# A change to a kernel

A Trainium2 kernel in raw Bass. Each change is traced through the code before it is run; then its result is given, and at the end why.

## The inputs

From the reference program:

~~~python
D_MODEL = 1024
BATCH = 1
SEQ = 512
DEPTH = 1
DEC_BATCH = 8
DEC_SEQ = 4
PAST_LEN = 4096
PAGE_SIZE = 128
HEAD_DIM = 64
Q_BLOCK = 128
NSA_HEADS = 8
NSA_KV_GROUPS = 2
NSA_HPG = NSA_HEADS // NSA_KV_GROUPS
CMP_LEN = 32
CMP_STRIDE = 16
CMP_HIDDEN = 2 * HEAD_DIM
SLC_LEN = 64
SLC_TOPN = 16
SLC_Q_BLOCK = 64
NSA_WIN = 512
FORCE_BONUS = 1.0e4
RWKV_HEADS = 8
RWKV_W = RWKV_HEADS * HEAD_DIM
R_DECAY = 64
R_ICLR = 64
R_GATE = 128
SHIFT_W = 3 * RWKV_W + R_DECAY + R_ICLR + R_GATE
GN_EPS = 64e-5
DIL_CONFIGS = ((128, 1), (512, 4), (2048, 16))
DIL_HPG = 4
DIL_HEADS = DIL_HPG * len(DIL_CONFIGS)
DIL_W = DIL_HEADS * HEAD_DIM
FF_HIDDEN = -(-8 * D_MODEL // (3 * 256)) * 256
NSA_Q = NSA_HEADS * HEAD_DIM
NSA_KV = 2 * NSA_KV_GROUPS * HEAD_DIM
NSA_GATE = 3 * NSA_HEADS
IN_SPLITS = (NSA_Q, NSA_KV, NSA_KV, NSA_KV, NSA_GATE, SHIFT_W, DIL_W, DIL_W, DIL_W, 3 * D_MODEL)
IN_W = sum(IN_SPLITS)
DEEPNORM_ALPHA = (2 * DEPTH) ** 0.25
DEEPNORM_BETA = (8 * DEPTH) ** -0.25
~~~

The reference program's inputs, by name, type and shape:

~~~text
x_prompt: float32 [1, 512, 1024]
x_sample: float32 [8, 4, 1024]
cache_nsa_cmp: float32 [1, 320, 2, 2, 128, 64]
cache_nsa_slc: float32 [1, 320, 2, 2, 128, 64]
cache_nsa_win: float32 [1, 8, 2, 2, 512, 64]
state_rwkv: float32 [1, 8, 8, 64, 64]
state_rwkv_shift: float32 [1, 8, 1, 1792]
cache_dil0: float32 [1, 8, 2, 4, 128, 64]
cache_dil1: float32 [1, 8, 2, 4, 512, 64]
cache_dil2: float32 [1, 8, 2, 4, 2048, 64]
page_table: int32 [8, 32]
c_prompt: float32 [1, 1024]
c_sample: float32 [8, 1024]
w_ada: float32 [1, 1024, 6144]
b_ada: float32 [1, 6144]
w_in: float32 [1, 1024, 8472]
phi_w1: float32 [1, 2, 32, 64, 128]
phi_pe: float32 [1, 2, 32, 64]
phi_w2: float32 [1, 2, 128, 64]
rw_mu: float32 [1, 1792]
rw_w0: float32 [1, 512]
rw_w2: float32 [1, 64, 512]
rw_a0: float32 [1, 512]
rw_a2: float32 [1, 64, 512]
rw_g2: float32 [1, 128, 512]
rw_kk: float32 [1, 512]
rw_ka: float32 [1, 512]
rw_rk: float32 [1, 8, 64]
rw_gn_g: float32 [1, 512]
rw_gn_b: float32 [1, 512]
w_br_a: float32 [1, 512, 1024]
w_br_b: float32 [1, 512, 1024]
w_br_c: float32 [1, 256, 1024]
w_o: float32 [1, 1024, 1024]
ln1_g: float32 [1, 1024]
ln1_b: float32 [1, 1024]
ln2_g: float32 [1, 1024]
ln2_b: float32 [1, 1024]
w_ffn1: float32 [1, 1024, 5632]
w_ffn2: float32 [1, 2816, 1024]
~~~

## The kernel

This version passes the check below. Parts that the changes do not touch are left out, as marked.

~~~python
import math
from contextlib import ExitStack
import numpy as np
import concourse.bass as bass
from concourse import mybir
P = 128
D = 1024
KD = D // P
SEQ = 512
DB, DT = 8, 4
NS = DB * DT
NT = SEQ + NS
HN = NT // 2
HD = 64
# ... lines 15 to 17 left out
GRP = 2
HPG = 4
# ... lines 20 to 24 left out
BIG = 1e30
DIL = ((128, 1), (512, 4), (2048, 16))
NC_P = (SEQ - 32) // 16 + 1
NC_S = (PAST + DT - 32) // 16 + 1
NBLK = PAST // 64 + 1
# ... lines 30 to 37 left out
AX = mybir.AxisListType.X
# ... lines 39 to 64 left out
def slopes(n):
    return [2.0 ** (-8.0 * (i + 1) / n) for i in range(n)]
class Chain:
    def __init__(self, eng, sem):
        self.eng, self.sem, self.n = eng, sem, 0
# ... lines 70 to 73 left out
def sem_maker(nc, ctx, phase):
# ... lines 75 to 78 left out
    def make(name):
        held.append(nc.alloc_semaphore(f"{phase}_{name}"))
# ... lines 81 to 84 left out
    return lambda name, shape, dt=F32: ctx.enter_context(nc.sbuf_tensor(f"{phase}_{name}", shape, dt))
def ps_maker(nc, ctx, phase):
    return lambda name, shape: ctx.enter_context(nc.psum_tensor(f"{phase}_{name}", shape, F32))
def conditioning(nc, a, m):
    with ExitStack() as ctx:
        sem, sb, ps = (f(nc, ctx, "ada") for f in (sem_maker, sb_maker, ps_maker))
# ... lines 91 to 95 left out
        wada = sb("wada", [P, 4, ADA_W])
# ... lines 97 to 185 left out
ADA_W = 2048
# ... lines 187 to 224 left out
    heads = [[next(p), i, p] for i, p in enumerate(programs)]
    while heads:
        first = min(heads, key=lambda x: (x[0], x[1]))
# ... lines 228 to 240 left out
        sem, sb, ps = (f(nc, ctx, "inp") for f in (sem_maker, sb_maker, ps_maker))
        self.nc, self.a, self.m = nc, a, m
        groups = [g for n in self.ORDER for g in GROUPS if TILE0[n] <= g[2] < TILE0[n] + TILES[n]]
        self.tiles = [(c + j * P, t0 + j, min(P, w - j * P)) for c, w, t0 in groups for j in range(-(-w // P))]
# ... lines 245 to 250 left out
        self.wh, self.wl = sb("wh", [P, 2, KD, P], F32R), sb("wl", [P, 2, KD, P], F32R)
# ... lines 252 to 264 left out
        self.ch = sem("ch")
    def at(self, n, k=0.0):
# ... lines 267 to 300 left out
        elif n in self.gates:
# ... lines 302 to 317 left out
        ident, acc, o = self.m["ident"], self.acc, self.o
# ... lines 319 to 418 left out
    for g, (win, _) in enumerate(DIL):
# ... lines 420 to 432 left out
        for g, (win, _) in enumerate(DIL):
# ... lines 434 to 442 left out
    for name, w, heads, rows, cut in (("dil2", 2048, 8, 1, 28), ("dil1", 512, 8, 4, 4), ("win", 512, 4, 4, 4), ("dil0", 128, 8, 16, 1)):
# ... lines 444 to 451 left out
    first, last = 15, len(proj.tiles) - 2
# ... lines 453 to 463 left out
CH = 64
# ... lines 465 to 472 left out
class Mixer:
    def __init__(self, nc, a, m, ctx, proj):
        sem, sb, ps = (f(nc, ctx, "rw") for f in (sem_maker, sb_maker, ps_maker))
# ... lines 476 to 493 left out
        self.S = sb("S", [P, 4, HD])
# ... lines 495 to 502 left out
        self.B, self.C, self.D = ps("B", [P, 2, 512]), ps("C", [P, 2, 512]), ps("D", [P, 512])
        self.uses = 0
        self.pach, self.sach, self.nach = (sem(n) for n in ("pach", "sach", "nach"))
        self.consts, self.sht, self.ch, self.free = (sem(n) for n in ("consts", "sht", "ch", "free"))
        self.pbl, self.mixed, self.squashed, self.lora, self.lorad, self.squares, self.summed, self.rooted = (
            sem(n) for n in ("pbl", "mixed", "squashed", "lora", "lorad", "squares", "summed", "rooted"))
        self.bonused, self.bsum, self.cumd, self.exps, self.final, self.turned, self.tkept = (
            sem(n) for n in ("bonused", "bsum", "cumd", "exps", "final", "turned", "tkept"))
# ... lines 511 to 513 left out
        self.s0, self.x1, self.x1k, self.osp, self.ok, self.u, self.uk, self.sd, self.sk, self.od, self.oadd, self.cch = (
            sem(n) for n in ("s0", "x1", "x1k", "osp", "ok", "u", "uk", "sd", "sk", "od", "oadd", "cch"))
        self.mean, self.cen, self.var, self.std, self.gated, self.normed, self.nch, self.back, self.fin, self.fink = (
            sem(n) for n in ("mean", "cen", "var", "std", "gated", "normed", "nch", "back", "fin", "fink"))
    at = staticmethod(lambda h: (slice((h % 2) * 64, (h % 2) * 64 + 64), h // 2))
# ... lines 519 to 737 left out
        pos, at = self.pos, self.at
        half = (slice(0, CH), slice(CH, P))
# ... lines 740 to 837 left out
        pos, at, C, S = self.pos, self.at, self.C, self.S
# ... lines 839 to 891 left out
        nc, C = self.nc, self.C
# ... lines 893 to 907 left out
    def state_vector(self, dve):
        C, S = self.C, self.S
# ... lines 910 to 992 left out
class SampleRecurrence:
    HR = HD // 2
    HH = HR // 2
    def __init__(self, nc, a, m, ot, sem, sb):
        self.a, self.out, self.ot = a, m["sample_state_out"], ot
        self.S = sb("sS", [P, self.HR, HD])
        self.tmp = sb("stmp", [P, self.HH, HD])[:, :, :]
        self.qs = sb("sq_", [P, DT, 6, HD])
        self.q = [self.qs[:, t] for t in range(DT)]
        self.vs = sb("vs", [P, DT, self.HR])
        self.sa = sb("sa", [P, self.HR])
        self.o = sb("o", [P, DT, self.HR])
        self.loaded, self.ch, self.done, self.back = (sem(s) for s in ("sloaded", "sch", "sdone", "sback"))
    def load(self, sp, part):
        st, HR = self.a["state_rwkv"][0].rearrange("b h i j -> (b h) i j"), self.HR
# ... lines 1008 to 1015 left out
    def vector(self, dve, start, pace):
# ... lines 1017 to 1020 left out
        for t in range(DT):
            r, d, k, kk, b = (self.q[t][:, j, :] for j in range(5))
            for i in range(2):
                at = start + pace * (2 * t + i)
                half = slice(i * self.HH, (i + 1) * self.HH)
# ... lines 1026 to 1060 left out
        sem, sb = (f(nc, ctx, "rws") for f in (sem_maker, sb_maker))
# ... lines 1062 to 1083 left out
class Compression:
    NSEQ = DB + 1
    NR = 6
    def __init__(self, nc, a, m, ctx):
        sem, sb, ps = (f(nc, ctx, "cmp") for f in (sem_maker, sb_maker, ps_maker))
# ... lines 1089 to 1104 left out
        first = sb("R", [P, 4, 2, 1024])
# ... lines 1106 to 1114 left out
        self.pT = ps("pT", [P, 4, 512])
# ... lines 1116 to 1151 left out
    def tensor(self, pe):
        m, pT, pH, pK, hid, w2 = self.m, self.pT, self.pH, self.pK, self.hid, self.w2
# ... lines 1154 to 1232 left out
    def scalar(self, act):
# ... lines 1234 to 1243 left out
        for w in range(len(self.steps)):
# ... lines 1245 to 1254 left out
            nc.scalar.activation(self.hid[:, w % 2, 0:nw], self.pH[:, w % 2, 0:nw], ACT.Gelu_apprx_tanh,
                                 bias=self.hc[:, c // 2:c // 2 + 1]).then_inc(self.act, 1)
    def vector(self, dve):
        m, pt = self.m, self.pt
        ch = Chain(dve, self.ix)
# ... lines 1260 to 1290 left out
                k = dve.tensor_copy(m["kcT"][gp, s, 0:NC_S], x[gp, 0:NC_S])
                if self.joint(i):
                    k = dve.tensor_copy(m["kcT"][gp, DB, 0:NC_P], x[gp, 257:257 + NC_P])
# ... lines 1294 to 1296 left out
                    k = dve.tensor_copy(m["vc"][0:n, s, h, gp], x[0:n, h * HD:(h + 1) * HD])
                if self.joint(i):
                    k = dve.tensor_copy(m["vc"][0:NC_P, DB, 0, gp], x[0:NC_P, 2 * HD:3 * HD])
# ... lines 1300 to 1313 left out
class Dilated:
    NK = 129
    PIECE = 43
    NB = 3
    def __init__(self, nc, a, m, ctx, cmp):
        sem, sb = (f(nc, ctx, "sdi") for f in (sem_maker, sb_maker))
# ... lines 1320 to 1322 left out
        self.qt = sb("qt", [NS, 768])
        self.q = sb("q", [P, 3, HD])
        self.bias = sb("bias", [P, 3, self.NK])
        self.s = sb("s", [P, 3, self.NK])
        self.st = sb("st", [P, 4, 3])
        self.tot = sb("tot", [P, 2])
        self.o = sb("o", [P, 3, 3, HD])
        self.oo = sb("oo", [P, HD])
        self.fl, self.qtr, self.qk, self.qst, self.loaded, self.sx, self.ex, self.ch, self.fin, self.ft, self.used = (
            sem(n) for n in ("fl", "qtr", "qk", "qst", "loaded", "sx", "ex", "ch", "fin", "ft", "used"))
        self.here = [sem(f"kv{i}") for i in range(self.NB)]
        keys = [[(g, 0, p) for p in range(3)] for g in range(3)]
# ... lines 1335 to 1363 left out
    def sync(self, sp):
# ... lines 1365 to 1367 left out
        sp.dma_start(self.bias[:, :, :], a["c_dbias"]).then_inc(self.loaded, 16)
        self.load(sp, 0)
        sp.wait_ge(self.qk, 2)
        sp.dma_start(a["QC"], self.qt[:, :]).then_inc(self.qst, 16)
        sp.wait_ge(self.qst, 16)
        for h in range(4):
            sp.dma_start(self.q[NS * h:NS * (h + 1), :, :],
                         a["QC"].rearrange("q (g h d) -> q g h d", g=3, h=4)[:, :, h, :]).then_inc(self.loaded, 16)
        for i in range(1, len(self.order)):
            if i >= self.NB:
                sp.wait_ge(self.used, i - self.NB + 1)
# ... lines 1379 to 1384 stand in the diff
            sp.dma_start(x["qA"][g * HD:(g + 1) * HD, :, :],
                         a["PT"][t + g * 256:t + (g + 1) * 256, 0:SEQ].rearrange("(n d) t -> d n t", d=HD)).then_inc(m["queries_in"], 16)
        sp.dma_start(x["distc"], a["c_distc"].rearrange("n p k -> p n k")).then_inc(m["keys_in"], 16)
        sp.wait_ge(self.used, last + 1)
        for i, (name, col) in enumerate((("kvs", "slc"), ("kvw", "win"))):
            t = TILE0[name] * P
            sp.dma_start(x["kA"][:, i, :], a["PT"][t:t + P, 0:SEQ]).then_inc(m["keys_in"], 16)
            c = TM_COL[col] + P
            sp.dma_start(x["vA"][:, i, :, :], a["TM"][0:SEQ, c:c + P].rearrange("(k p) c -> p k c", p=P)).then_inc(m["keys_in"], 16)
        sp.wait_ge(self.used, last + 2)
        sp.dma_start(x["dist"], a["c_dist"].rearrange("n p k -> p n k")).then_inc(m["keys_in"], 16)
    def at(self, i, k):
        return 0.5 + 1.8 * i + k
    def tensor(self, pe):
# ... lines 1399 to 1408 left out
        pe.wait_ge(cmp.ok, len(cmp.steps))
        pe.transpose(cmp.pK[0:HD, 0, 0:P], self.oo[:, :], m["ident"][:, :]).then_inc(self.ft, 1)
    def scalar(self, act):
        nc, s, st = self.nc, self.s, self.st
        for g in range(3):
            yield self.at(self.order.index((g, 0, 2)), 1.7)
            act.wait_ge(self.sx, g + 1)
            nc.scalar.activation(s[:, g, :], s[:, g, :], ACT.Exp, bias=st[:, 0, g:g + 1], accum_out=st[:, 1, g:g + 1]).then_inc(self.ex, 1)
        yield self.at(len(self.order), -0.2)
        act.wait_ge(self.sx, 4)
# ... lines 1419 to 1426 stand in the diff
        c = Chain(dve, self.ch)
        yield -2
        dve.wait_ge(self.qtr, 1)
        dve.tensor_scalar(qt[:, 0:512], cmp.pH[0:NS, 1, :], HD ** -0.5, None, ALU.mult).then_inc(self.qk, 1)
        dve.tensor_scalar(qt[:, 512:768], cmp.pK[0:NS, 1, 0:256], HD ** -0.5, None, ALU.mult).then_inc(self.qk, 1)
        n = self.PIECE
        for i, (g, v, p) in enumerate(self.order):
            x = self.kv[:, i % self.NB]
            r = slice(p * n, (p + 1) * n)
# ... lines 1436 to 1439 left out
            if v == 0:
# ... lines 1441 to 1444 left out
                if p == 2:
                    yield self.at(i, 1.6)
                    c(dve.tensor_tensor(s[:, g, :], s[:, g, :], self.bias[:, g, :], ALU.add))
                    dve.tensor_reduce(st[:, 0, g:g + 1], s[:, g, :], AX, ALU.max, negate=True).then_inc(self.sx, 1)
            else:
                dve.wait_ge(self.ex, g + 1)
# ... lines 1451 to 1455 left out
        dve.tensor_reduce(tot[:, 0:1], st[:, 0, :], AX, ALU.min).then_inc(self.sx, 1)
# ... lines 1457 to 1459 left out
        dve.wait_ge(self.ex, 4)
# ... lines 1461 to 1466 left out
        dve.scalar_tensor_tensor(oo[:, :], o[:, 2, 0, :], st[:, 2, 2:3], oo[:, :], ALU.mult, ALU.add).then_inc(self.fin, 1)
# ... lines 1468 to 1471 left out
            dve.tensor_copy(m["ocT"][r, h // 2, SEQ:NT], cmp.pK[0:HD, 0, NS * h:NS * (h + 1)])
# ... lines 1473 to 1552 left out
def merge(nc, a, m):
    BR = (("w_br_a", "oaT", 4), ("w_br_b", "obT", 4), ("w_br_c", "ocT", 2))
    NB = 10
    with ExitStack() as ctx:
        sem, sb, ps = (f(nc, ctx, "mrg") for f in (sem_maker, sb_maker, ps_maker))
        w = sb("w", [P, 3, NB, P])
        wh, wl = sb("wh", [P, 2, NB, P], F32R), sb("wl", [P, 2, NB, P], F32R)
# ... lines 1560 to 1565 left out
        xloaded, xhigh, xlow, whigh, wlow, sig, done, used, ch, out, oused, merged = (
# ... lines 1567 to 1576 left out
        with nc.Block() as block:
# ... lines 1578 to 1610 left out
            def _(act):
                def weights(i):
                    act.wait_ge(loaded[i % 3], arrived(i))
                    if i >= 2:
                        act.wait_ge(done if i < KD + 2 else out, 3 * (i - 1) if i < KD + 2 else i - KD - 1)
                    nc.scalar.activation(wh[:, i % 2, 0:chunks(i)], w[:, i % 3, 0:chunks(i)], ACT.Copy).then_inc(whigh, 1)
# ... lines 1617 to 1662 left out
            def _(dve):
                c = Chain(dve, ch)
                def weights(i):
                    dve.wait_ge(whigh, i + 1)
                    split_low(dve, wl[:, i % 2, 0:chunks(i)], w[:, i % 3, 0:chunks(i)], wh[:, i % 2, 0:chunks(i)]).then_inc(wlow, 1)
# ... lines 1668 to 1706 left out
def feed_forward(nc, a, m):
# ... lines 1708 to 1712 left out
    with ExitStack() as ctx:
        sem, sb, ps = (f(nc, ctx, "ffn") for f in (sem_maker, sb_maker, ps_maker))
        fh, fl = sb("fh", [P, NF, NT], F32R), sb("fl", [P, NF, NT], F32R)
        w, wh, wl = m["fw"], m["fwh"], m["fwl"]
# ... lines 1717 to 1720 left out
        hsplit, whigh, wsplit, done, sd, used, used2, ch = (sem(s) for s in ("hsplit", "whigh", "wsplit", "done", "sd", "used", "used2", "ch"))
# ... lines 1722 to 1736 left out
        with nc.Block() as block:
# ... lines 1738 to 1791 left out
            def _(act):
                def shift(k):
# ... lines 1794 to 1799 left out
                    nc.scalar.activation(tmps[k % 3][:, 0:SEQ], m["xT"][:, k, 0:SEQ], ACT.Identity,
                                         bias=m["modT"][:, 3 * KD + k, 0:1], scale=m["modT"][:, 4 * KD + k, 0:1]).then_inc(shifted, 1)
# ... lines 1802 to 1805 left out
                def weights(i):
                    nk = PIECES[i][3]
                    act.wait_ge(loaded[i % 3], 16 * (i // 3))
                    act.wait_ge(done, i - 2)
                    nc.scalar.activation(wh[:, i % 3, 0:nk], w[:, i % 3, 0:nk], ACT.Copy).then_inc(whigh, 1)
# ... lines 1811 to 1836 left out
            def _(dve):
# ... lines 1838 to 1840 left out
                def scale(k):
# ... lines 1842 to 1862 left out
                def split(i):
                    nk = PIECES[i][3]
                    dve.wait_ge(whigh, i - 2)
                    split_low(dve, wl[:, i % 3, 0:nk], w[:, i % 3, 0:nk], wh[:, i % 3, 0:nk]).then_inc(wsplit, 1)
# ... lines 1867 to 1888 left out
                for j, (t, h) in enumerate(work):
                    if j % 2 == 0:
                        dve.wait_ge(turned, j + 1)
                        dve.tensor_copy(ys[j][0:rows(t), :], banks[0:rows(t), j % 8, :]).then_inc(kept[0], 1)
# ... lines 1893 to 1996 stand in the diff
                            pe.wait_ge(mread, 1)
                        pe.wait_ge(wl[l % 4], 16 * (l // 4 + 1))
                        modulation_step(pe, pM[:, :], m["cT"], wada[:, l % 4, :], l % KD).then_inc(mstep, 1)
                    if i in turn_at:
# ... lines 2001 to 2109 stand in the diff
                        dve.wait_ge(mturned, n + 1)
                        c(modulation_rows(dve, m, pM[:, :], (2 + 2 * n) * KD))
                        if n:
                            c(dve.tensor_scalar(m["modT"][:, 4 * KD:5 * KD, :], m["modT"][:, 4 * KD:5 * KD, :], 1.0, None, ALU.add))
                        dve.sem_inc(mread, 1)
# ... lines 2115 to 2131 stand in the diff
    HALVES = ((0, 33), (33, NBLK))
    with ExitStack() as ctx:
        sem, sb, ps = (f(nc, ctx, "sna") for f in (sem_maker, sb_maker, ps_maker))
        K = sb("K", [P, 6, 2048])
        V = sb("V", [P, 6, 2048])
        KT = sb("KT", [P, 8, 512])
        qd = sb("qd", [P, 2, HPG, NS])
        QD = sb("QD", [P, DB, 32])
        QX = sb("QX", [P, DB, 2, GRP, 32])
# ... lines 2141 to 2152 left out
        score = sb("score", [P, 2, NBLK])
# ... lines 2154 to 2172 left out
        at = NBLK * NBLK + 33 * NBLK
# ... lines 2174 to 2178 left out
        pS = ps("pS", [P, 2, 512])
# ... lines 2180 to 2182 left out
        pO = ps("pO", [P, 512])
        lq_, lc, ln_, lt, lv, zero, built, kt, kk, su, sx, new, nadd = (sem(x) for x in (
# ... lines 2185 to 2188 left out
        mx, ex, tr, tk, pv, od, nt, nk, fin, ft, ch = (sem(x) for x in ("mx", "ex", "tr", "tk", "pv", "od", "nt", "nk", "fin", "ft", "ch"))
# ... lines 2190 to 2202 left out
        with nc.Block() as block:
# ... lines 2204 to 2234 left out
            def _(pool):
# ... lines 2236 to 2242 left out
                def keys(item):
                    if item in (4, 5):
                        pool.wait_ge(kt, 4 * (item - 3))
                    elif item >= 6:
                        pool.wait_ge(kt, last_turn(item - 6))
                    gather(K[:, slot_of(item)], 0, item, kg[slot_of(item)])
                def values(j):
                    dst, done, _ = value_home(j)
                    if j < 4:
                        pool.wait_ge(rk, 2)
                    elif j < 6:
                        pool.wait_ge(wpv, 2)
                    elif j < 8:
                        pool.wait_ge(kt, last_turn(j + 4))
                    elif j < 12:
                        pool.wait_ge(pv, 4)
                    elif j < 14:
                        pool.wait_ge(pv, 8)
                    else:
                        pool.wait_ge(kt, last_turn(j - 2))
                    gather(dst, 2, j, done)
# ... lines 2264 to 2283 left out
            def output(copy, i):
                f, g, n = i // 8, i // 4 % 2, i % 4
                r = slice((n % 2) * HD, (n % 2) * HD + HD)
                src = pK[g * HD:(g + 1) * HD, f, 0:P].rearrange("p (b g q n) -> p g n b q", b=4, g=2, q=DT)[:, g, n]
                copy(m["oaT"][r, 2 * g + n // 2, SEQ + 16 * f:SEQ + 16 * f + 16].rearrange("p (b q) -> p b q", q=DT), src)
            @block.tensor
            def _(pe):
                ident = m["ident"]
                def turn(k):
# ... lines 2293 to 2296 left out
                    else:
                        item = (k - 8) // 16 * 4 + b
# ... lines 2299 to 2315 left out
                def units():
# ... lines 2317 to 2392 left out
                def selected():
# ... lines 2394 to 2404 left out
                    def values(f, t):
                        n = 8 * f + t
                        pe.wait_ge(tk, n + 1)
                        if t == 0:
                            pe.wait_ge(wod if f == 0 else od, 2 if f == 0 else 1)
                        h, lq = t // 4, t % 4
                        homes = [value_home(8 * f + 4 * h + b) for b in range(4)]
                        for _, done, count in homes:
                            pe.wait_ge(done, count)
                        for j in range(4):
                            l = 4 * lq + 2 * (j % 2) + j // 2
                            for b in range(4):
                                v = homes[b][0].rearrange("p (g x) -> p g x", g=GRP)[:, :, l * HD:(l + 1) * HD]
                                i = pe.matmul(pO[32 * b:32 * b + 32, 256 + f * P:256 + (f + 1) * P], pp[:, n % 2, j * P + 32 * b:j * P + 32 * b + 32], v,
                                              start=(t == 0 and j == 0), stop=False)
                        i.then_inc(pv, 1)
# ... lines 2421 to 2444 left out
            def _(act):
                def units():
# ... lines 2447 to 2498 left out
            def _(dve):
                c = Chain(dve, ch)
                def first():
# ... lines 2502 to 2591 left out
                def selected():
                    late = []
                    for j in range(16):
# ... lines 2595 to 2601 left out
                        dve.sem_inc(sx, 1)
                def masked():
                    for f in range(2):
                        for w in range(8):
# ... lines 2606 to 2609 left out
                            dve.wait_ge(sx, 3 + 8 * f + w)
# ... lines 2611 to 2617 left out
                        dve.tensor_reduce(sst[:, f, 0:1], smax[:, f, :], AX, ALU.max, negate=True).then_inc(mx, 1)
                def last():
                    for f in range(2):
                        yield 72.5 if f == 0 else 96
                        dve.wait_ge(ex, 4 * f + 4)
# ... lines 2623 to 2628 left out
                weave(first(), window(), selected(), masked(), last())
                dve.wait_ge(ft, 1)
                for i in range(8):
                    output(dve.tensor_copy, i)
def build(nc, a):
    with ExitStack() as ctx:
        def sb(name, shape, dt=F32):
            return ctx.enter_context(nc.sbuf_tensor(name, shape, dt))
        m = {
            "ident": sb("ident", [P, P]), "headones": sb("headones", [P, P]),
# ... lines 2639 to 2644 stand in the diff
            m[name] = ctx.enter_context(nc.semaphore(name))
        with ExitStack() as mixer:
            m["obT"] = mixer.enter_context(nc.sbuf_tensor("obT", [P, 4, NT], F32))
            with ExitStack() as first:
                for name in ("hh", "hl"):
                    m[name] = first.enter_context(nc.sbuf_tensor(name, [P, KD, NT], F32R))
                for phase in FIRST:
                    phase(nc, a, m)
            for name, chunks in (("oaT", 4), ("ocT", 2)):
# ... lines 2654 to 2665 left out
            m["fw"] = mixer.enter_context(nc.sbuf_tensor("fw", [P, 3, KD, P], F32))
# ... lines 2667 to 2678 left out
def constants():
    c = {}
    c["ident"] = np.eye(P, dtype=np.float32)
    c["headones"] = np.kron(np.eye(2), np.ones((HD, HD))).astype(np.float32)
    c["reset"] = np.tile((np.arange(SEQ) % CH != 0).astype(np.float32), (P, 1))
    s, t = np.arange(P)[:, None] % CH, np.arange(CH)[None, :]
    mk = [((s // (2 * n) == t // (2 * n)) & (s // n % 2 == 0) & (t // n % 2 == 1)) for n in (1, 2, 4, 8, 16, 32)]
    mk += [s < t, s <= t, (s // 2 == t // 2) & (s % 2 == 1) & (t % 2 == 0), s == t]
    c["masks"] = np.stack(mk).astype(np.float32)
# ... lines 2688 to 2696 stand in the diff
    c["same"] = (r[:, None] // 4 == r[None, :] // 4).astype(np.float32)
    w, j = np.arange(2 * P)[:, None] * 16, np.arange(NBLK)[None, :] * 64
    c["ovl"] = ((w < j + 64) & (w + 31 >= j)).astype(np.float32)
    c["forced"] = np.tile(1e4 * np.isin(np.arange(NBLK), (0, NBLK - 2, NBLK - 1)), (P, 1)).astype(np.float32)
    c["tri"] = np.tril(np.ones((NBLK, NBLK)), -1).astype(np.float32)
    l = np.array([2 * lp + par for par in range(2) for lp in range(2)])
    x = np.concatenate([(4 * np.arange(P)[None, :] + l[:, None]).ravel(), 512 + np.arange(DT)])
    rel = 512 + q[:, None] - x[None, :]
    c["wbias"] = np.where((rel >= 0) & (rel <= 512), -slope[:, None] * rel, -BIG).astype(np.float32)
# ... lines 2706 to 2743 left out
    for i, (shape, name) in enumerate(_OUTS):
        args["o_" + name] = nc.dram_tensor(f"out_{i}_dram", shape, F32, kind="ExternalOutput").ap()
    for name, shape in _SCRATCH:
# ... lines 2747 to 2750 left out
~~~

## The check

Each version is built for the chip and then run in the instruction-level simulator with its race detector on. The run must end, and the outputs must be finite and agree with the reference within bounds. A version can fail by a data race, a semaphore race, a deadlock, NaN or inf, wrong values, a read of memory that it has not written, or a refusal by the build. The simulator fills memory that was never written with NaN and refuses most reads of bytes that still belong to an earlier tile. The race detector takes semaphore waits and drains, with what follows from them, as order. Queue order serves between TensorE's matmuls and transposes, except in the row-tile case below; on another engine it does not order a compute instruction's write after an earlier compute instruction's read, whatever the distance. It also counts as data races, when nothing orders them, two engines on one PSUM bank and 32-partition quadrant, reads included; two matmuls from different row tiles of one tiling mode into one bank and quadrant; and two Pool instructions in which different Q7 cores both read or both write the same 16 partitions, the cores being counted from each operand's start partition. A wait on an engine's compute instruction covers its earlier compute instructions. Most reads of SBUF or PSUM bytes last written under another tensor's name are refused, padding included.

## Change 1, to the kernel above

~~~diff
--- before.py
+++ after.py
@@ -1379,6 +1379,7 @@
             self.load(sp, i)
         last = len(self.order) - self.NB + 1
         x = prompt_tiles(m)
+        sp.dma_start(m["qscale"][:, :], a["c_qscale"]).then_inc(m["queries_in"], 16)
         sp.wait_ge(self.used, last)
         t = TILE0["qa"] * P
         for g in range(GRP):
@@ -1419,8 +1420,9 @@
         nc.scalar.activation(st[:, 3, :], st[:, 0, :], ACT.Exp, scale=-1.0, bias=self.tot[:, 0:1]).then_inc(self.ex, 1)
         yield 50
         qA = prompt_tiles(self.m)["qA"]
-        act.wait_ge(self.m["queries_in"], 32)
-        nc.scalar.activation(qA, qA, ACT.Copy, scale=HD ** -0.5).then_inc(self.m["queries_scaled"], 1)
+        act.wait_ge(self.m["queries_in"], 48)
+        for n in range(HPG):
+            nc.scalar.activation(qA[:, n, :], qA[:, n, :], ACT.Identity, scale=self.m["qscale"][:, n:n + 1]).then_inc(self.m["queries_scaled"], 1)
     def vector(self, dve):
         cmp, m = self.cmp, self.m
         q, qt, s, st, tot, o, oo = self.q, self.qt, self.s, self.st, self.tot, self.o, self.oo
@@ -1893,104 +1895,129 @@
 def prompt_attention(nc, a, m):
     SA = slopes(GRP * HPG)
     SC = slopes(12)
-    units = [(qt, "A", h) for qt in range(4) for h in range(8)] + [(qt, "C", h) for qt in range(4) for h in range(4)]
+    units = [(qt, "A", n) for qt in range(4) for n in range(HPG)] + [(qt, "C", n) for qt in range(4) for n in range(2)]
     NU = len(units)
-    mod_at = [4 + l for l in range(KD)] + [17 + l for l in range(KD)]
-    turn_at = [mod_at[KD - 1] + 3, mod_at[2 * KD - 1] + 3]
-    outs = [(31, 0, 4), (33, 4, 4), (35, 8, 4), (38, 12, 4), (46, 16, 4), (53, 20, 4)]
+    NA = 4 * HPG
+    mod_at = [2 + l for l in range(KD)] + [13 + l for l in range(KD)]
+    turn_at = [mod_at[KD - 1] + 2, mod_at[2 * KD - 1] + 2]
+    scale_at = 9
     with ExitStack() as ctx:
         sem, sb, ps = (f(nc, ctx, "pat") for f in (sem_maker, sb_maker, ps_maker))
         qC = sb("qC", [P, 6, SEQ])
         kC = sb("kC", [P, 6, SEQ])
         vC = sb("vC", [P, 4, 768])
         qA, kA, vA, dist, distc = (prompt_tiles(m)[n] for n in ("qA", "kA", "vA", "dist", "distc"))
-        s = sb("s", [P, 3, 3, SEQ])
-        pT = sb("pT", [P, 2, 3, SEQ])
-        st = sb("st", [P, 6, 4, 4])
-        tot = sb("tot", [P, 6, 2])
-        oc = sb("oc", [P, NU // 2, P])
-        pS = ps("pS", [P, 3, 512])
+        s = sb("s", [P, 3, 3, 2, SEQ])
+        pT = sb("pT", [P, 3, 2, SEQ])
+        dg = sb("dg", [P, 2, 6, P])
+        st = sb("st", [P, 4, 4, 6])
+        tot = sb("tot", [P, 4, 2, 2])
+        pS = ps("pS", [P, 2, 2, 512])
         pX = ps("pX", [P, 2, 512])
-        pO = ps("pO", [P, 2, 512])
+        pO = ps("pO", [P, 4, P])
         pM = ps("pM", [P, 512])
         wada = sb("wada", [P, 4, ADA_W])
         mm = sb("mm", [P, 2, 512])
-        qs, sc, sr, sx, sxt, ex, ee, tr, tk, pv, oe, ch = (
-            sem(n) for n in ("qs", "sc", "sr", "sx", "sxt", "ex", "ee", "tr", "tk", "pv", "oe", "ch"))
+        qs, sc, sr, sxt, ex, ee, diag, tr, tk, pv, oe, ch = (
+            sem(n) for n in ("qs", "sc", "sr", "sxt", "ex", "ee", "diag", "tr", "tk", "pv", "oe", "ch"))
         wl = [sem(f"wl{i}") for i in range(4)]
         mstep, mevac, mturned, mread = (sem(n) for n in ("mstep", "mevac", "mturned", "mread"))
-        loadedC, oturned, okept = sem("loadedC"), sem("oturned"), sem("okept")
+        loadedC = sem("loadedC")
         NLOADC = 16 * 3
-        def branch(u, b):
-            qt, kind, h = units[u]
+        def keys(u, b):
+            qt, kind, _ = units[u]
+            if kind == "A":
+                return (0, NC_P) if b == 0 else (0, (qt + 1) * P)
+            k0 = max(0, qt - 1) if b == 0 else 0
+            return k0, (qt + 1 - k0) * P
+        def head(u, j):
+            qt, kind, n = units[u]
+            return HPG * j + n if kind == "A" else 2 * n + j
+        def operands(u, b, j):
+            qt, kind, n = units[u]
             qc = slice(qt * P, (qt + 1) * P)
+            r = slice(j * HD, (j + 1) * HD)
+            k0, w = keys(u, b)
             if kind == "A":
-                g, n = h // HPG, h % HPG
-                r = slice(g * HD, (g + 1) * HD)
-                if b == 0:
-                    return qA[r, n, qc], m["kcT"][r, DB, 0:NC_P], 0, NC_P, [m["vc"][0:NC_P, DB, 0, r]], SA[h], distc[:, qt, 0:NC_P]
-                return (qA[r, n, qc], kA[r, b - 1, 0:(qt + 1) * P], 0, (qt + 1) * P,
-                        [vA[:, b - 1, k, r] for k in range(qt + 1)], SA[h], dist[:, 0, (3 - qt) * P:SEQ])
-            r = slice((h % 2) * HD, (h % 2) * HD + HD)
-            t = 2 * b + h // 2
-            k0 = max(0, qt - 1) if b == 0 else 0
-            c0 = (4 * b + h) * HD
-            return (qC[r, t, qc], kC[r, t, k0 * P:(qt + 1) * P], k0 * P, (qt + 1 - k0) * P,
-                    [vC[:, k, c0:c0 + HD] for k in range(k0, qt + 1)], SC[4 * b + h],
-                    dist[:, 1 + b, (3 - qt + k0) * P:SEQ])
-        others = lambda u: len([x for x in range(u) if units[x][1] == "C"])
+                return qA[r, n, qc], m["kcT"][r, DB, 0:NC_P] if b == 0 else kA[r, b - 1, 0:w]
+            return qC[r, 2 * b + n, qc], kC[r, 2 * b + n, k0 * P:k0 * P + w]
+        def bias(u, b, j):
+            qt, kind, n = units[u]
+            k0, w = keys(u, b)
+            if kind == "A":
+                return (distc[:, qt, 0:w] if b == 0 else dist[:, 0, (3 - qt) * P:SEQ]), SA[head(u, j)]
+            return dist[:, 1 + b, (3 - qt + k0) * P:SEQ], SC[4 * b + head(u, j)]
+        def value_tiles(u, b, j):
+            qt, kind, n = units[u]
+            k0, w = keys(u, b)
+            if kind == "A":
+                r = slice(j * HD, (j + 1) * HD)
+                return [m["vc"][0:NC_P, DB, 0, r]] if b == 0 else [vA[:, b - 1, k, r] for k in range(qt + 1)]
+            c = (4 * b + head(u, j)) * HD
+            return [vC[:, k, c:c + HD] for k in range(k0, qt + 1)]
+        def tiles(u, b):
+            return -(-keys(u, b)[1] // P)
+        def items(u, b):
+            return [(0, 1)] if tiles(u, b) <= 2 else [(0,), (1,)]
+        first = [0]
+        for w in range(3 * NU):
+            first.append(first[-1] + len(items(w // 3, w % 3)))
+        others = lambda u: max(0, u - NA)
         with nc.Block() as block:
             @block.sync
             def _(sp):
+                def weights(l):
+                    t = (2 + 2 * (l // KD)) * KD * P
+                    sp.dma_start(wada[:, l % 4, :], a["w_ada"][0, l % KD * P:(l % KD + 1) * P, t:t + ADA_W]).then_inc(wl[l % 4], 16)
+                for l in range(4):
+                    weights(l)
                 for buf, name in ((qC, "qc"), (kC, "kc")):
                     t = TILE0[name] * P
                     sp.dma_start(buf[:, :, :], a["PT"][t:t + 768, 0:SEQ].rearrange("(n p) t -> p n t", p=P)).then_inc(loadedC, 16)
                 c = TM_COL["vc"]
                 sp.dma_start(vC[:, :, :], a["TM"][0:SEQ, c:c + 768].rearrange("(k p) c -> p k c", p=P)).then_inc(loadedC, 16)
-                for l in range(2 * KD):
-                    if l >= 4:
-                        sp.wait_ge(mstep, l - 3)
-                    t = (2 + 2 * (l // KD)) * KD * P
-                    sp.dma_start(wada[:, l % 4, :], a["w_ada"][0, l % KD * P:(l % KD + 1) * P, t:t + ADA_W]).then_inc(wl[l % 4], 16)
+                for l in range(4, 2 * KD):
+                    sp.wait_ge(mstep, l - 3)
+                    weights(l)
                 new_cache_rows(sp, a, m["token_rows_out"])
             @block.tensor
             def _(pe):
                 def score(u, b):
-                    if u:
-                        pe.wait_ge(sr, 3 * (u - 1) + b + 1)
-                    q, k, _, n, _, _, _ = branch(u, b)
-                    pe.matmul(pS[:, b, 0:n], q, k, start=True, stop=True).then_inc(sc, 1)
+                    w = 3 * u + b
+                    if w >= 2:
+                        pe.wait_ge(sr, 2 * (w - 1))
+                    for j in range(2):
+                        q, k = operands(u, b, j)
+                        pe.matmul(pS[:, w % 2, j, 0:keys(u, b)[1]], q, k, start=True, stop=True).then_inc(sc, 1)
                 def turn(u, b):
                     w = 3 * u + b
-                    pe.wait_ge(ex, 3 * u + b + 1)
-                    if w >= 2:
-                        pe.wait_ge(tk, w - 1)
-                    n = branch(u, b)[3]
-                    for k in range(-(-n // P)):
-                        c = min(P, n - k * P)
-                        i = pe.transpose(pX[0:c, w % 2, k * P:(k + 1) * P], s[:, u % 3, b, k * P:k * P + c], m["ident"][:, :])
-                    i.then_inc(tr, 1)
-                def values(u):
-                    if u >= 2:
-                        pe.wait_ge(oe, u - 1)
-                    for b in range(3):
-                        pe.wait_ge(tk, 3 * u + b + 1)
-                        vs = branch(u, b)[4]
-                        for k, v in enumerate(vs):
-                            i = pe.matmul(pO[:, u % 2, b * HD:(b + 1) * HD], pT[0:v.shape[0], u % 2, b, k * P:(k + 1) * P], v,
-                                          start=(k == 0), stop=(k == len(vs) - 1))
+                    pe.wait_ge(diag, u + 1)
+                    n, at = keys(u, b)[1], tiles(u, b) * P
+                    for x, heads in enumerate(items(u, b)):
+                        item = first[w] + x
+                        if item >= 2:
+                            pe.wait_ge(tk, item - 1)
+                        for y, j in enumerate(heads):
+                            for k in range(tiles(u, b)):
+                                c = min(P, n - k * P)
+                                i = pe.matmul(pX[0:c, item % 2, y * at + k * P:y * at + (k + 1) * P], s[:, u % 3, b, j, k * P:k * P + c],
+                                              dg[:, u % 2, 3 * j + b, :], start=True, stop=True)
+                        i.then_inc(tr, 1)
+                def values(u, b):
+                    w = 3 * u + b
+                    if b == 0 and u >= 4:
+                        pe.wait_ge(oe, u - 3)
+                    pe.wait_ge(tk, first[w + 1])
+                    vs = [value_tiles(u, b, j) for j in range(2)]
+                    for k in range(len(vs[0])):
+                        for j in range(2):
+                            v = vs[j][k]
+                            i = pe.matmul(pO[j * HD:(j + 1) * HD, u % 4, :], v, pT[0:v.shape[0], w % 3, j, k * P:(k + 1) * P],
+                                          start=(b == 0 and k == 0), stop=(b == 2 and k == len(vs[0]) - 1))
                     i.then_inc(pv, 1)
-                def out(n):
-                    _, first, count = outs[n]
-                    pe.wait_ge(oe, 2 * (first + count))
-                    if n:
-                        pe.wait_ge(okept, n)
-                    else:
-                        pe.wait_ge(mread, 2)
-                    for j in range(count):
-                        i = pe.transpose(pM[:, j * P:(j + 1) * P], oc[:, first + j, :], m["ident"][:, :])
-                    i.then_inc(oturned, 1)
-                for i in range(NU + 6):
+                pe.wait_ge(m["queries_scaled"], HPG)
+                pe.wait_ge(m["keys_in"], 16 * 6)
+                for i in range(NU + 3):
                     if i in mod_at:
                         l = mod_at.index(i)
                         if l == KD:
@@ -2001,109 +2028,114 @@
                         n = turn_at.index(i)
                         pe.wait_ge(mevac, n + 1)
                         modulation_turn(pe, pM[:, :], mm[:, n], m["ident"]).then_inc(mturned, 1)
+                    if i == NA:
+                        pe.wait_ge(qs, 6)
+                    if i < NU:
+                        score(i, 0)
+                    if 3 <= i:
+                        values(i - 3, 2)
                     if 2 <= i < NU + 2:
                         turn(i - 2, 0)
+                    if i < NU:
+                        score(i, 1)
+                    if 2 <= i < NU + 2:
                         turn(i - 2, 1)
+                        values(i - 2, 0)
                     if i < NU:
-                        if i == 0:
-                            pe.wait_ge(m["queries_scaled"], 1)
-                            pe.wait_ge(m["keys_in"], 16 * 6)
-                        elif i == 32:
-                            pe.wait_ge(qs, 1)
-                        for b in range(3):
-                            score(i, b)
+                        score(i, 2)
                     if 2 <= i < NU + 2:
                         turn(i - 2, 2)
-                    if 3 <= i < NU + 3:
-                        values(i - 3)
-                    for n in range(len(outs)):
-                        if outs[n][0] == i:
-                            out(n)
+                        values(i - 2, 1)
             @block.scalar
             def _(act):
-                for i in range(NU + 6):
-                    if i == 8:
-                        act.wait_ge(loadedC, NLOADC)
-                        nc.scalar.activation(qC[:, :, :], qC[:, :, :], ACT.Copy, scale=HD ** -0.5).then_inc(qs, 1)
+                def exps(u, b):
+                    w = 3 * u + b
+                    for j in range(2):
+                        x = s[:, u % 3, b, j, 0:keys(u, b)[1]]
+                        act.wait_ge(sr, 2 * w + j + 1)
+                        nc.scalar.activation(x, x, ACT.Exp, scale=-1.0, bias=st[:, u % 4, 0, 3 * j + b:3 * j + b + 1],
+                                             accum_out=st[:, u % 4, 1, 3 * j + b:3 * j + b + 1]).then_inc(ex, 1)
+                def keep(u, b):
+                    w = 3 * u + b
+                    n = tiles(u, b) * P
+                    r = min(keys(u, b)[1], P)
+                    if w >= 3:
+                        act.wait_ge(pv, w - 2)
+                    for x, heads in enumerate(items(u, b)):
+                        item = first[w] + x
+                        act.wait_ge(tr, item + 1)
+                        nc.scalar.activation(pT[0:r, w % 3, heads[0]:heads[-1] + 1, 0:n],
+                                             pX[0:r, item % 2, 0:len(heads) * n].rearrange("p (j q) -> p j q", q=n), ACT.Copy).then_inc(tk, 1)
+                for i in range(NU + 2):
+                    if scale_at <= i < scale_at + 6:
+                        if i == scale_at:
+                            act.wait_ge(loadedC, NLOADC)
+                        t = i - scale_at
+                        nc.scalar.activation(qC[:, t, :], qC[:, t, :], ACT.Identity, scale=m["qscale"][:, HPG + t:HPG + t + 1]).then_inc(qs, 1)
                     if i + 1 in turn_at:
                         n = turn_at.index(i + 1)
                         act.wait_ge(mstep, KD * (n + 1))
                         nc.scalar.activation(mm[:, n, :], pM[:, :], ACT.Copy).then_inc(mevac, 1)
-                    if 2 <= i < NU + 2:
-                        u = i - 2
-                        if u >= 2:
-                            act.wait_ge(pv, u - 1)
-                        for b in range(3):
-                            n = branch(u, b)[3]
-                            r = min(n, P)
-                            c = -(-n // P) * P
-                            w = 3 * u + b
-                            act.wait_ge(tr, w + 1)
-                            nc.scalar.activation(pT[0:r, u % 2, b, 0:c], pX[0:r, w % 2, 0:c], ACT.Copy).then_inc(tk, 1)
-                    for n, (at, first, count) in enumerate(outs):
-                        if at + 1 == i or (i == NU + 5 and at == i):
-                            act.wait_ge(oturned, n + 1)
-                            x = pM[:, :].rearrange("p (c q) -> p c q", c=4)
-                            if n < 4:
-                                nc.scalar.activation(m["oaT"][:, :, n * P:(n + 1) * P], x, ACT.Copy).then_inc(okept, 1)
-                            else:
-                                for j in range(2):
-                                    qt = 2 * (n - 4) + j
-                                    k = nc.scalar.activation(m["ocT"][:, :, qt * P:(qt + 1) * P], x[:, 2 * j:2 * j + 2], ACT.Copy)
-                                k.then_inc(okept, 1)
-                    if i < NU:
-                        for b in range(3):
-                            n = branch(i, b)[3]
-                            act.wait_ge(sx, 3 * i + b + 1)
-                            nc.scalar.activation(s[:, i % 3, b, 0:n], s[:, i % 3, b, 0:n], ACT.Exp, bias=st[:, i % 6, 0, b:b + 1],
-                                                 accum_out=st[:, i % 6, 1, b:b + 1]).then_inc(ex, 1)
-                        if units[i][1] == "C":
-                            act.wait_ge(sxt, others(i) + 1)
-                            nc.scalar.activation(st[:, i % 6, 3, 0:3], st[:, i % 6, 0, 0:3], ACT.Exp, scale=-1.0,
-                                                 bias=tot[:, i % 6, 0:1]).then_inc(ee, 1)
+                    for b in range(3):
+                        if i >= 2:
+                            keep(i - 2, b)
+                        if i < NU:
+                            exps(i, b)
+                    if i < NU and units[i][1] == "C":
+                        act.wait_ge(sxt, others(i) + 1)
+                        e = st[:, i % 4, 3, :]
+                        nc.scalar.activation(e, e, ACT.Exp).then_inc(ee, 1)
             @block.vector
             def _(dve):
                 c = Chain(dve, ch)
-                dve.wait_ge(m["keys_in"], 16 * 6)
                 def biased(u, b):
-                    _, _, _, n, _, slope, dm = branch(u, b)
-                    dve.wait_ge(sc, 3 * u + b + 1)
-                    if u >= 3:
-                        dve.wait_ge(tr, 3 * (u - 3) + b + 1)
-                    dve.scalar_tensor_tensor(s[:, u % 3, b, 0:n], dm, -slope, pS[:, b, 0:n], ALU.mult, ALU.add).then_inc(sr, 1)
-                def top(u, b):
-                    n = branch(u, b)[3]
-                    dve.wait_ge(sr, 3 * u + b + 1)
-                    x = st[:, u % 6, 0, b:b + 1]
-                    if units[u][1] == "A" and b == 0:
-                        c(dve.tensor_reduce(x, s[:, u % 3, b, 0:n], AX, ALU.max, negate=True))
-                        dve.tensor_scalar(x, x, 1e20, None, ALU.min).then_inc(sx, 1)
-                    else:
-                        dve.tensor_reduce(x, s[:, u % 3, b, 0:n], AX, ALU.max, negate=True).then_inc(sx, 1)
+                    w = 3 * u + b
+                    for j in range(2):
+                        x, slope = bias(u, b, j)
+                        n = keys(u, b)[1]
+                        dve.wait_ge(sc, 2 * w + j + 1)
+                        if u >= 3:
+                            dve.wait_ge(tr, first[w - 9 + 1])
+                        dve.tensor_tensor_reduce(s[:, u % 3, b, j, 0:n], pS[:, w % 2, j, 0:n], x, -slope, 1e20, ALU.add, ALU.min,
+                                                 st[:, u % 4, 0, 3 * j + b:3 * j + b + 1]).then_inc(sr, 1)
+                pair = lambda x: x.rearrange("p (j b) -> p j b", j=2)
+                def shares(u):
+                    top, e, t = pair(st[:, u % 4, 0, :]), pair(st[:, u % 4, 3, :]), tot[:, u % 4, 0, :]
+                    dve.wait_ge(sr, 6 * u + 6)
+                    c(dve.tensor_reduce(t, top, AX, ALU.min))
+                    dve.tensor_tensor(e, t.unsqueeze(2).to_broadcast([P, 2, 3]), top, ALU.subtract).then_inc(sxt, 1)
                 def weights(u):
-                    qt, kind, h = units[u]
-                    dve.wait_ge(ex, 3 * u + 3)
-                    den, w, e = (st[:, u % 6, j, 0:3] for j in (1, 2, 3))
+                    qt, kind, n = units[u]
+                    dve.wait_ge(ex, 6 * u + 6)
+                    den, w, e = (st[:, u % 4, x, :] for x in (1, 2, 3))
                     if kind == "A":
-                        g = m["gateP"][:, qt, 3 * h:3 * h + 3]
+                        g = m["gateP"][:, qt, :].rearrange("p (j n b) -> p j n b", j=GRP, n=HPG)[:, :, n, :]
                         c(dve.tensor_scalar(den, den, 1e-30, None, ALU.max))
                         c(dve.reciprocal(den, den))
-                        c(dve.tensor_tensor(w, den, g, ALU.mult))
+                        c(dve.tensor_tensor(pair(w), pair(den), g, ALU.mult))
                     else:
+                        t = tot[:, u % 4, 1, :]
                         dve.wait_ge(ee, others(u) + 1)
                         c(dve.tensor_tensor(den, den, e, ALU.mult))
-                        c(dve.tensor_reduce(tot[:, u % 6, 1:2], den, AX, ALU.add))
-                        c(dve.reciprocal(tot[:, u % 6, 1:2], tot[:, u % 6, 1:2]))
-                        c(dve.tensor_scalar(w, e, tot[:, u % 6, 1:2], None, ALU.mult))
-                def combine(u):
-                    h = units[u][2]
-                    dve.wait_ge(pv, u + 1)
-                    o = oc[:, u // 2, (h % 2) * HD:(h % 2) * HD + HD]
-                    x = lambda b: pO[:, u % 2, b * HD:(b + 1) * HD]
-                    w = lambda b: st[:, u % 6, 2, b:b + 1]
-                    c(dve.tensor_scalar(o, x(0), w(0), None, ALU.mult))
-                    c(dve.scalar_tensor_tensor(o, x(1), w(1), o, ALU.mult, ALU.add))
-                    dve.scalar_tensor_tensor(o, x(2), w(2), o, ALU.mult, ALU.add).then_inc(oe, 1)
+                        c(dve.tensor_reduce(t, pair(den), AX, ALU.add))
+                        c(dve.reciprocal(t, t))
+                        c(dve.tensor_tensor(pair(w), pair(e), t.unsqueeze(2).to_broadcast([P, 2, 3]), ALU.mult))
+                    if u >= 2:
+                        dve.wait_ge(tr, first[3 * (u - 1)])
+                    dve.tensor_tensor(dg[:, u % 2, :, :], m["ident"][:, :].unsqueeze(1).to_broadcast([P, 6, P]),
+                                      w.unsqueeze(2).to_broadcast([P, 6, P]), ALU.mult).then_inc(diag, 1)
+                def output(u):
+                    qt, kind, n = units[u]
+                    qc = slice(qt * P, (qt + 1) * P)
+                    dve.wait_ge(pv, 3 * u + 3)
+                    if kind == "A":
+                        r = slice((n % 2) * HD, (n % 2) * HD + HD)
+                        for j in range(2):
+                            i = dve.tensor_copy(m["oaT"][r, 2 * j + n // 2, qc], pO[j * HD:(j + 1) * HD, u % 4, :])
+                    else:
+                        i = dve.tensor_copy(m["ocT"][:, n, qc], pO[:, u % 4, :])
+                    i.then_inc(oe, 1)
+                dve.wait_ge(m["keys_in"], 16 * 6)
                 for i in range(NU + 4):
                     if i - 1 in turn_at:
                         n = turn_at.index(i - 1)
@@ -2115,17 +2147,14 @@
                     if i < NU:
                         biased(i, 0)
                         biased(i, 1)
-                        top(i, 0)
-                        biased(i, 2)
-                        top(i, 1)
-                        top(i, 2)
-                        if units[i][1] == "C":
-                            dve.wait_ge(sx, 3 * i + 3)
-                            dve.tensor_reduce(tot[:, i % 6, 0:1], st[:, i % 6, 0, 0:3], AX, ALU.min).then_inc(sxt, 1)
                     if 1 <= i <= NU:
                         weights(i - 1)
+                    if i < NU:
+                        biased(i, 2)
+                        if units[i][1] == "C":
+                            shares(i)
                     if i >= 4:
-                        combine(i - 4)
+                        output(i - 4)
 def sample_nsa(nc, a, m):
     W = 512
     NU = 8 + 64
@@ -2639,6 +2668,7 @@
             "prm": sb("prm", [P, NPROW]), "gateP": sb("gateP", [P, 4, 24]),
             "cT": sb("cT", [P, KD, 32]),
             "modT": sb("modT", [P, MODT, 1 + DB]),
+            "qscale": sb("qscale", [P, HPG + 6]),
         }
         for name in ("copied", "shift_rows_out", "token_rows_out", "sample_state_out", "prompt_state_out", "y_out0", "y_out1",
                      "queries_in", "queries_scaled", "keys_in"):
@@ -2688,9 +2718,12 @@
     c["lane"] = (np.arange(P, dtype=np.int32) % 8).reshape(P, 1)
     rel = np.arange(P)[:, None] - np.arange(SEQ)[None, :] + SEQ - P
     ok = [rel >= 0] + [(rel >= 0) & (rel <= w) & (rel % d == 0) for w, d in DIL]
-    c["dist"] = np.stack([np.where(o, rel, BIG) for o in ok]).astype(np.float32)
+    c["dist"] = np.stack([np.where(o, -rel, -BIG) for o in ok]).astype(np.float32)
     rel = np.arange(SEQ).reshape(4, P, 1) - (16 * np.arange(32) + 31)
-    c["distc"] = np.where(rel >= 0, rel, BIG).astype(np.float32)
+    c["distc"] = np.where(rel >= 0, -rel, -BIG).astype(np.float32)
+    half = np.arange(P) // HD
+    slope = [np.array(slopes(GRP * HPG))[HPG * half + n] for n in range(HPG)] + [np.array(slopes(12))[2 * t + half] for t in range(6)]
+    c["qscale"] = (HD ** -0.5 / np.stack(slope, 1)).astype(np.float32)
     r = np.arange(P)
     q, slope = r // 4 % 4, np.array(slopes(8))[r // 16 % 2 * 4 + r % 4]
     c["cbias"] = (-slope[:, None] * (PAST + q[:, None] - 16 * np.arange(NC_S) - 31)).astype(np.float32)
~~~

### Trace

1. Inventory of the diff.
- Dilated.sync: a DMA of `c_qscale` into `m["qscale"]`, adding 16 to `queries_in`.
- Dilated.scalar: the wait rises to 48, and four Identity activations scale `qA[:, n, :]`, so `queries_scaled` reaches 4.
- prompt_attention setup: 24 units of two heads each; `s`, `pT`, `dg`, `st`, `tot` have new shapes; PSUM is `pS` [P,2,2,512], `pX` [P,2,512], `pO` [P,4,P], `pM` [P,512].
- sync: the four first `wada` loads go first.
- tensor: `score`, `turn` against diagonals, `values` accumulating over three branches into `pO`.
- scalar: `exps`, `keep`, the qC scaling, one `e` activation.
- vector: `biased` by `tensor_tensor_reduce`, `shares`, `weights`, `output`.
- build: the `qscale` tile. constants: `dist` and `distc` negated, `qscale` added.

2. Query scaling. Is `queries_in` 48 reachable and complete? Two query DMAs and the qscale one give 3*16 = 48, so the full count means that all have landed. PE waits `queries_scaled, HPG` = 4, and four activations increment it. Each `n` touches its own slice. Sound on the printed lines.

3. The arithmetic. `qscale` column n is HD^-0.5 / slopes(8)[4*half + n], and `head` for A is 4j+n: equal. Column 4+t uses slopes(12)[2t+half]; with t = 2b+n that is 4b+2n+half, and `bias` uses SC[4b+2n+j]: equal. Read as (pS + dist) * -slope with a min reduction starting at 1e20, `s` holds the negated biased score and `st[..0..]` the negated maximum. Exp with scale -1 and that bias is then right. For a fully masked cmp row, `s` is at least 2^-8 * 1e30 = 3.9e27, above 1e20, so exp gives 0, `den` is clamped to 1e-30, and 0 * 1e30 stays 0. The argument order of `tensor_tensor_reduce` is not printed, so this reading is taken from the call alone.

4. Diagonal transposition. `turn` uses `s` [q, keys] as stationary and `dg` [q, q] as moving: out[c, q] = s[q, c] * w[q]. Index 3j+b agrees in `st`, `pair` and `dg`. For C, `e = t - top` gives m_b - M, as wanted. The gate view with j, n, b out of 24 columns matches head 4j+n. No fault here.

5. PSUM budget: `pS` 4 banks, `pX` 2, `pM` 1, and `pO` is 4*128*4 = 2048 bytes, one bank. Eight in all, so it fits. The four slots `u % 4` of `pO` thus share one bank, where the removed code had two banks.

6. `pS` order. `score(u,b)` with w >= 2 waits `sr` 2(w-1), which is both heads of w-2, the previous users of pair w%2. For w = 2 that is sr >= 2; for w = 71, sr >= 140. The two heads sit in different banks, so rows 0-63 and 64-127 never meet in one bank. Closed.

7. `pX` order. Item k >= 2 waits `tk` k-1, so item k-2 has been evacuated, and `keep` waits `tr` item+1. Two heads with at most two tiles take 4*128 = 512 columns, one bank. Closed by those two waits.

8. Could the order stall? At PE trip i, `turn(i-2,0)` needs diag i-1, made by `weights(i-2)` in DVE trip i-1 from `ex` 6(i-1), which ACT reaches in trip i-2. `biased(i,*)` needs turns of unit i-3, done in PE trip i-1. `score(i,2)` needs sr of (i,0). `keep(i-2,b)` needs values(i-3,b), issued no later than the start of PE trip i. `values(u,0)` in trip u+2 needs oe u-3, i.e. output(u-4) in DVE trip u. No cycle. The qC scaling runs in ACT trips 9 to 14, before PE's wait for qs 6 at trip 16.

9. Accumulation in `pO`. Does a start clear an open group? PE runs values(i-3,2), which closes its group, before values(i-2,0), which starts the next. The two heads write partitions 0-63 and 64-127, different quadrants. A start clears bits and not data, so finished slots keep their values. No wrong sums from this.

10. `pO` between engines. `output(u)` waits `pv, 3 * u + 3` and reads `pO[..., u % 4, :]` on DVE. PE's only guard is `if b == 0 and u >= 4: pe.wait_ge(oe, u - 3)`. Does anything keep PE off the bank during output(0)? DVE reaches output(0) in trip 4, after `biased(4, 2)`, whose wait is sc >= 2*14+2 = 30. PE meets that with score(4,2) in its trip 4. After this score, PE runs turn(2,2) and then values(2,1), which writes slot 2 of the same bank on all four quadrants.

11. Do other waits order values(2,1) after output(0)? `turn(2,2)` waits diag >= 3, from weights(2) in DVE trip 3, earlier than output(0). `values(2,1)` waits tk of (2,1), made by ACT's keep(2,1), which needs tr and pv >= 5 (w = 7), and ahead of it on ACT in that trip stand keep(2,0) and exps(4,0), the latter needing sr of (4,0). None follows output(0). In the other direction, output(0) needs only pv 3, while values(2,1) raises pv to 8. So neither order is forced.

12. Later accesses. PE trip 5 opens with score(5,0), waiting sr >= 28, which is biased(4,1) and still before output(0). values(2,2) then writes the bank with only tk as guard. The middle trip is alike: output(10) in DVE trip 14 faces values(12,1). The four-slot rule protects slot contents but not the bank. By the Trainium skill's PSUM page, a TensorE write and a VectorE read of one bank and quadrant collide even at disjoint columns, with wrong data or an error.

13. Remaining places. `pT` slot w%3 is guarded by pv w-2, and `dg` slot u%2 by tr first[3(u-1)]. `s` slot u%3 is guarded by tr of the same branch. `pM` handovers keep mevac, mturned and mread. The printed SBUF growth is about 12 KiB net in this phase; the total cannot be formed because the persistent tiles are left out.

14. Weighing. The build seems to accept the shapes, with the reduce instruction and space as residual doubts. The semaphore counts close and the values are right. The certain fault is the single `pO` bank, written by PE in values(u+2,1) and later with no order against DVE's output(u). The first meeting is at output(0), and the expected result is a reported PSUM bank race.

Verdict before the run: it fails with a data race (chance of passing: 5 in 100).

### Result

The version failed with a data race.

~~~text
PsumBankConflict: PSUM bank conflict (core 0): DVE READ(pat_pO) and the earlier PE WRITE(pat_pO) both use PSUM bank 6, partitions 0-31, and nothing orders them: the earlier instruction is PE instruction #7559 and engine DVE is only synchronized with PE instructions through #7556.
Prior Instruction I-13014 :  PE Matmult wait:S[pat_tk]>=8 out=[dt.float32@pat_pO_set+256:[[512, 64], [1, 128]]] in=[dt.float32@pat_pT_set+1024:[[3072, 128], [1, 128]], dt.float32@shared_set+3776:[[8256, 128], [1, 64]]] start_tensor_calc=False stop_tensor_calc=False tile_size=(128, 64) tile_position=(0, 0) 
Current Instruction I-14752 : DVE TensorCopy wait:S[pat_pv]>=3 out=[dt.float32@oaT_set:[[2176, 64], [1, 128]]] in=[dt.float32@pat_pO_set:[[512, 64], [1, 128]]] 
~~~

## Trying a fix

Steps 10 to 12 found this: `pat_pO_set+256` is slot 2, written by values(2,1) under `pat_tk` >= 8, while output(0) reads slot 0 under `pat_pv` >= 3, all in bank 6. With eight banks taken, a repair must order every output between two units' groups.

~~~diff
--- before.py
+++ after.py
@@ -2006,6 +2006,6 @@
                 def values(u, b):
                     w = 3 * u + b
-                    if b == 0 and u >= 4:
-                        pe.wait_ge(oe, u - 3)
+                    if b == 0 and u:
+                        pe.wait_ge(oe, u)
                     pe.wait_ge(tk, first[w + 1])
                     vs = [value_tiles(u, b, j) for j in range(2)]
@@ -2148,4 +2148,6 @@
                         biased(i, 0)
                         biased(i, 1)
+                    if 3 <= i < NU + 3:
+                        output(i - 3)
                     if 1 <= i <= NU:
                         weights(i - 1)
@@ -2154,6 +2156,4 @@
                         if units[i][1] == "C":
                             shares(i)
-                    if i >= 4:
-                        output(i - 4)
 def sample_nsa(nc, a, m):
     W = 512
~~~

`output(u)` follows `pv` 3u+3, and `values(u+1, 0)` now follows `oe` u+1, so the bank changes hands both ways. The new risk is a deadlock: output must precede `biased(u+3, 2)`, whose score stands behind the new wait. It now does, and needs only values(u,2), which PE issues before score(u+3,1). The last three outputs fall in trips NU to NU+2. A second fault or wrong values may still hide behind the first, but passing is likelier. Chance of passing: 83 in 100.

The patched version passed the check.

The run confirms the three hunks together: the race is gone, and no deadlock or second fault showed. No hunk was run alone, and the patched version was not run on a chip. The patch cures the fault by real order in both directions. It gives up the overlap of `output(u)` with later units' groups, such as `values(u+2, 1)`, so four slots no longer help. In the paragraph before the patch, "must order every output between two units' groups" is too strong: with one bank an output may also be ordered between two branches' groups of a later unit, and a layout that gives `pO` another bank would be another way.

## Why change 1 failed

The deciding rule is that two engines may not touch one bank and quadrant without order, even at disjoint columns. It stands in the check and in the Trainium skill's PSUM page. Before the change, `pO` had two banks by unit parity and `values` waited `oe, u - 1`, which kept PE off the bank being read. That page reports error 1004 and wrong reads on trn2, so an overlap on a chip would give that error or wrong data (not run).

The trace in hindsight. The verdict was right, by the right cause. Steps 10 and 11 decided it, and they hold when recounted. So do the eight banks of step 5, `sr` 28 for `score(5,0)` in step 12 and about 12 KiB of growth in step 13 (18432+6144-12288 = 12288 bytes, and 16 more for `tot`). Step 12 is wrong in one detail: `mod_at` holds 5, so PE trip 5 opens with a modulation step and `score(5,0)` comes after it. That step waits only for a `wada` load, so it gives no order after output(0). Step 3 rested on a guess at the argument order of `tensor_tensor_reduce`. The patched version keeps that call and passes, which settles that reading and the build doubt. The space doubt of step 13 is settled too, since the SBUF tiles are unchanged. The `pM` remark in step 13 leaned partly on left-out lines. No second fault was named, and none showed.

To carry over. When a change packs rotating PSUM slots into one bank, check that waits order each engine's accesses to that bank and quadrant, reads included, against every other engine's, also those to other slots, and not only against reuse of the same slot.
